# A change to a kernel

A Trainium2 kernel in raw Bass. Each change is traced through the code before it is run; then its result is given, and at the end why.

## The inputs

From the reference program:

~~~python
D_MODEL = 2048
BATCH = 1
SEQ = 256
DEPTH = 1
ATTN_HEAD_DIM = 64
D_ATTN = D_MODEL // 2
N_ATTN_HEADS = D_ATTN // ATTN_HEAD_DIM
ROT_DIM = ATTN_HEAD_DIM // 4
ROPE_THETA = 500000.0
DILATED_PATTERNS = ((128, 1), (512, 4), (2048, 16))
ATTN_BLOCK = 128
SSM_HEAD_DIM = 64
D_SSM = D_MODEL // 2
N_SSM_HEADS = D_SSM // SSM_HEAD_DIM
SSM_GROUPS = 4
SSM_STATE = 128
CONV_WIDTH = 4
SSD_CHUNK = 128
D_CONV = D_SSM + 2 * SSM_GROUPS * SSM_STATE
DT_MIN = 1e-3
DT_MAX = 1e-1
D_MIX = D_ATTN + D_SSM
D_IN = 3 * D_ATTN + D_SSM + D_CONV + N_SSM_HEADS
N_MEM = 256
N_CROSS_HEADS = 4
CROSS_HEAD_DIM = 128
D_CROSS = N_CROSS_HEADS * CROSS_HEAD_DIM
D_FF = 4 * D_MODEL
EPS = 1e-6
D_RNN = D_MODEL
RNN_BLOCKS = 16
RNN_BLOCK = D_RNN // RNN_BLOCKS
RNN_CONV = 4
LRU_C = 8.0
HEAD_DIM = 128
N_HEADS = D_MODEL // HEAD_DIM
N_KV_HEADS = 4
GROUP = N_HEADS // N_KV_HEADS
IDX_HEADS = 16
IDX_DIM = 64
TOPK_MAX = 256
Q_BLOCK = 128
ROPE_FRAC = 4
FFN_CONV = 3
LN_EPS = 1e-5
D_IN_2 = sum(SPLITS)
def setup_inputs(seed=0):
    out = dict(first_inputs(seed))
    for name, value in second_inputs(seed + 1).items():
        if name != "x":
            out[name + "_2"] = value
    return out
def setup_inputs(seed=0):
    import zlib
    import numpy as np
    out = dict(_drawn_inputs(seed))
    spreads = {}
    factors = {'g_cross': 6.183, 'g_mem': 4.419, 'g_cq': 4.916, 'g_ck': 6.498}
    for name, (base, spread) in spreads.items():
        noise = np.random.default_rng([zlib.crc32(name.encode()), seed]).standard_normal(out[name].shape)
        drawn = base * np.exp(spread * noise) if base else spread * noise
        out[name] = jnp.asarray(drawn.astype(out[name].dtype))
    for name, factor in factors.items():
        out[name] = (out[name] * factor).astype(out[name].dtype)
    return out
~~~

## The kernel

This version passes the check below. Parts that the changes do not touch are left out, as marked.

~~~python
from contextlib import ExitStack
import numpy as np
import concourse.bass as bass
from concourse import mybir
F32 = mybir.dt.float32
F32R = mybir.dt.float32r
I32 = mybir.dt.int32
ALU = mybir.AluOpType
ACT = mybir.ActivationFunctionType
AX_X = mybir.AxisListType.X
RAW = 5
RING = 4
# ... lines 13 to 33 left out
def col_layout():
    names = [("conv_w", 64), ("conv_b", 16), ("lru_ba", 16), ("lru_bi", 16), ("ffn_wg", 132), ("ffn_bg", 44),
# ... lines 36 to 38 left out
             ("ln1_b", 16), ("ffn_wu", 132), ("ffn_bu", 44), ("ln2_g", 16), ("ln2_b", 16)]
# ... lines 40 to 59 left out
def granules():
# ... lines 61 to 85 left out
    add("k2", 0, 8)
    add("v2", 0, 8)
    for job, n in (("q2", 4), ("xr", 4), ("gr", 4), ("rnn", 4), ("att", 4), ("w_out2", 4)):
        for c in range(n):
            add(job, c, 8)
    for r, (c0, n) in enumerate(ROUNDS):
        for c in range(c0, c0 + n):
            add("w_gate2", c, 8)
            add("w_lin2", c, 8)
        for c in range(4):
# ... lines 96 to 101 stand in the diff
ON_PE = {"norm_sum", "dt_rows", "dt_sums", "cb_pe", "xs_pe", "ssd_spread", "ssd_y", "ssm_sum",
         "ssm_spread", "qk_sum", "qk_spread", "qk_rot", "sm_qk", "sm_tr", "sm_av", "hn_sum", "hn_spread", "qi_rot",
         "kw_pe", "ix_qk", "lru_pe", "ln_mean", "ln_mrow", "ln_s1", "ln_s2", "ln_rows"}
class Bufs:
    def __init__(self, n, slots, wait):
        self.n, self.wait, self.load, self.booked, self.of, self.over = n, wait, [0] * slots, [], {}, {}
    def span(self, take, give):
        return range(take, max(give + self.wait, take + 1))
    def book(self, key, take, give, step, count):
        for t in self.span(take, give):
            self.load[t] += 1
            assert self.load[t] <= self.n, key
        self.booked.append((take, give, key, step, count))
# ... lines 115 to 121 left out
class Plan:
    def __init__(self):
# ... lines 124 to 137 left out
        for g in range(4, len(self.grans)):
            self.high_at.setdefault(self.slot[new - 1] + 3 if g == new + 3 else self.slot[g - 3], []).append(g)
            early, late = g - new in (2, 3), 4 <= g - new <= 8
            self.low_at.setdefault(self.slot[new - 1] + 3 if early else self.slot[g - 1 if late else g - 2], []).append(g)
        self.chunks = list(self.first)
        self.due, self.latest, self.count_of = {}, {}, {}
        self.T, self.P, self.B = Bufs(NT, self.slots, 1), Bufs(NP, self.slots, 1), Bufs(NB, self.slots, 0)
# ... lines 145 to 153 left out
    def chain(self, t, unit, steps, *bufs, apart=()):
        off = [0]
        for one, two in zip(steps, steps[1:]):
            off.append(off[-1] + (two not in ON_PE or one in ON_PE or two in apart))
        t = max([t] + [self.latest.get(step, 0) - o for step, o in zip(steps, off)])
        at = [(pool, key, off[steps.index(take)], steps.index(give)) for pool, key, take, give in bufs]
# ... lines 160 to 163 left out
        for pool, key, a, i in at:
            pool.book(key, t + a, t + off[i], steps[i], self.count_of[steps[i]])
# ... lines 166 to 176 left out
def norm_steps(P, n, sq):
    acc, add = None, 0
    for u, t in enumerate(sq):
# ... lines 180 to 186 left out
        else:
            was, add = add, max(t, add) + 1
            P.put(f"norm_add{n}", u, add)
            P.T.book(("norm", n, u), t, add, f"norm_add{n}", u)
# ... lines 191 to 193 left out
    end = P.chain(add + 2, n, ("norm_sum", "norm_rs", "norm_spread", "norm_row"),
                  (P.B, ("norm", n), "norm_sum", "norm_row"))
    for s in range(acc, add + 1):
        P.T.load[s] -= 1
    P.T.book(("norm", n, 0), acc, [t for t, x in P.due["norm_sum"].items() if n in x][0], "norm_sum", n + 1)
# ... lines 199 to 201 left out
def head_steps(P, u, t):
# ... lines 203 to 207 left out
    for H in heads(u):
        bufs += [(P.P, ("sm", H), "sm_max", "sm_tr"), (P.T, ("sm", H), "sm_copy", "sm_av"),
                 (P.B, ("sm_qk", H), "sm_qk", "sm_exp" if cross else "sm_max"),
                 (P.B, ("sm_tr", H), "sm_tr", "sm_copy"),
                 (P.B, ("sm_av", H), "sm_av", "co_l" if cross else "sm_out")]
    return P.chain(t, u, steps, *bufs, apart=("sm_tr",) if 4 <= u < 8 else ())
def ln_steps(P, l, job, c0, add, u0):
    e = [P.end(job, c0 + c) for c in range(4)]
    t = P.chain(e[0] + 3, l, ("ln_mean", "ln_mu", "ln_mrow", "ln_shiftrow"),
                (P.B, ("ln_mean", l), "ln_mean", "ln_shiftrow"))
# ... lines 218 to 221 left out
    for u in range(8):
# ... lines 223 to 225 left out
        if 1 <= u < 6:
            acc = max(acc, sq[u]) + 1
            P.put("ln_acc", (l, u), acc)
            P.T.book(("ln_sq", l, u), sq[u], acc, "ln_acc", 6 * l + u)
            if u == 1:
                one = acc
    P.put("ln_acc", (l, 6), acc + 1)
    s1 = max(acc + 3, e[3] - 1)
    late = max(s1 + 1, sq[7] + 1)
    P.put("ln_s1", l, s1)
    P.T.book(("ln_x", l), one, s1, "ln_s1", l + 1)
    P.T.book(("ln_sq", l, 0), sq[0], s1, "ln_s1", l + 1)
    for u in (6, 7):
        P.T.book(("ln_sq", l, u), sq[u], late, "ln_s2", l + 1)
    for i, step in enumerate(("ln_s2", "ln_stat", "ln_rows")):
        P.put(step, l, late + i)
    P.B.book(("ln_s", l), s1, late + 10, "ln_y", 16 * l + 16)
    for u in range(8):
        t = late + 3 + u
        end = t + 1 if l else t + 3
        P.put("ln_y", (l, u), t)
        if l == 0:
            P.put("ln_hi", u, t + 1)
            P.put("ln_lo", u, t + 1)
        P.put("ln_fin", (l, u), end)
        P.T.book(("ln_y", l, u), t, end, "ln_fin", 8 * l + u + 1)
def make_plan():
    P = Plan()
    E, T, B = P.end, P.T, P.B
    for f in range(8, 16, 2):
# ... lines 256 to 263 left out
    acs = P.chain(E("dt") + 1, 0, ("dt_copy", "dt_rows", "dt_x", "dt_exp", "dt_one", "dt_ln", "dt_end", "dt_sums",
                                   "dt_acs"),
                  (T, ("dt",), "dt_copy", "dt_rows"), (B, ("dt_rows",), "dt_rows", "dt_x"),
                  (B, ("dt_sums",), "dt_sums", "dt_acs"))
# ... lines 268 to 274 left out
    for j in range(8):
        t = E("qkqk"[j // 2], j // 4) + 1 + j % 2
        rope.append(P.chain(t, j, ("qk_scale", "qk_sq", "qk_sum", "qk_rs", "qk_wide", "qk_spread", "qk_gain", "qk_rot",
                                   "qk_rope"),
                            (T, ("qk", j), "qk_sq", "qk_rope"), (B, ("qk", j), "qk_sum", "qk_rope")))
# ... lines 280 to 282 left out
    for g in range(4):
        P.chain(conv + 1 + g, g, ("cb_pe", "cb_mask"), (B, ("cb", g), "cb_pe", "cb_mask"))
        xs = P.chain(max(acs, conv + 1) + g, g, ("xs_pe", "xs_mul"), (B, ("xs", g), "xs_pe", "xs_mul"))
    t = max(xs + 1, z0 + 1)
    for u in range(8):
        t = max(t, (z0, z0 + 1, z - 1, z)[u // 2] + 1)
        bufs = [(B, ("ssd_spread", u), "ssd_spread", "ssd_exp"), (T, ("ssd", u), "ssd_out", "ssd_out")]
        for h in (2 * u, 2 * u + 1):
            bufs += [(P.P, ("ssd", h), "ssd_exp", "ssd_y"), (B, ("ssd_y", h), "ssd_y", "ssd_out")]
        t = P.chain(t, u, ("ssd_spread", "ssd_exp", "ssd_mask", "ssd_y", "ssd_out"), *bufs) - 1
        if u % 2:
            ssm = P.chain(t + 4, u // 2, ("ssm_sq", "ssm_sum", "ssm_rs", "ssm_spread", "ssm_gain"),
                          (T, ("ssm", u // 2), "ssm_sq", "ssm_sum"), (B, ("ssm", u // 2), "ssm_sum", "ssm_gain"))
# ... lines 296 to 318 left out
    for u in range(4):
        P.chain(E(("w_ck", "w_cq")[u // 2]) + 1 + u % 2, u,
                ("hn_scale", "hn_sq", "hn_sum", "hn_rs", "hn_spread", "hn_gain"),
                (T, ("hn", u), "hn_sq", "hn_sum"), (B, ("hn", u), "hn_sum", "hn_gain"))
# ... lines 323 to 342 left out
    for u in range(4):
        qi = P.chain(E("qi", u // 2) + 1 + u % 2, u, ("qi_copy", "qi_rot", "qi_rope"),
                     (T, ("qi", u), "qi_rope", "qi_rope"), (B, ("qi", u), "qi_rot", "qi_rope"))
    P.chain(E("kiwi") + 1, 0, ("kw_copy", "kw_pe", "kw_wi", "kw_ki"), (T, ("kw",), "kw_copy", "kw_ki"),
            (B, ("kw_dup",), "kw_pe", "kw_ki"), (B, ("kw_tr",), "kw_pe", "kw_wi"))
    for u in range(8):
        bufs = []
        for h in (2 * u, 2 * u + 1):
            bufs += [(T, ("ix", h), "ix_relu", "ix_acc"), (B, ("ix", h), "ix_qk", "ix_relu")]
# ... lines 352 to 362 left out
    for u in range(8):
        t = E("gr", u // 2) + 1 + u % 2
        P.chain(t, u, ("gr_sq", "gr_poly", "gr_tanh", "gr_gelu"))
        T.book(("gr", u), t, t + 3 + GELU_WAIT[u], "gr_mul", u + 1)
# ... lines 367 to 372 left out
    for u in range(8):
        t = P.chain(E("xr", u // 2) + 1 + u % 2, u, ("xr_tap", "xr_taps"))
        steps = ("lru_pe", "lru_tanh", "lru_la", "lru_exp", "lru_m", "lru_sqrt", "lru_scan")
        t = P.chain(t + 2, u, steps, (B, ("lru", 2 * u), "lru_pe", "lru_tanh"), (B, ("lru", 2 * u + 1), "lru_pe", "lru_tanh"),
# ... lines 377 to 388 left out
        P.chain(max([s for s, x in P.due["at_mul"].items() if u in x][0], P.slot[P.first["att", 3] + u]) + 1, u,
                ("mg_hi", "mg_lo"))
    ln_steps(P, 0, "w_out2", 0, "add2", 0)
    for c in range(11):
        for b in range(2):
# ... lines 394 to 397 left out
            T.book(("gt", u), t, s + 2, "mu_mul", u + 1)
# ... lines 399 to 401 left out
    for bufs in (P.T, P.P, P.B):
        bufs.settle()
    return P
class Signals:
    def __init__(self, nc, ctx, plan):
        self.nc, self.ctx, self.plan, self.sems = nc, ctx, plan, {}
    def __getitem__(self, step):
        while step in SHARED:
            step = SHARED[step]
        if step not in self.sems:
            self.sems[step] = self.ctx.enter_context(self.nc.semaphore("s_" + step))
# ... lines 413 to 422 left out
    def wait_ge(self, sem, value):
        if self.seen.get(sem.name, 0) < value:
            self.seen[sem.name] = value
            self.e.wait_ge(sem, value)
# ... lines 427 to 435 left out
def two(x):
    return x.rearrange("p (a t) -> p a t", a=2)
def flat(x):
    return x.rearrange("p a t -> p (a t)")
def twice(x):
    return x.unsqueeze(1).to_broadcast([128, 2, 256])
def f32(x):
    return x.bitcast(F32)
def program(nc, A):
    CL, CN = cst_layout()
    VL, VN = col_layout()
    P = make_plan()
    ctx = ExitStack()
    with ctx:
# ... lines 450 to 455 left out
        stat = sb("stat", [128, 24])
        xT = sb("xT", [128, 16, 256])
# ... lines 458 to 461 left out
        rb = sb("rb", [128, 4, 256])
# ... lines 463 to 511 left out
        def V(name, i=0, n=1):
            a, _ = VL[name]
            return cols[:, a + i:a + i + n]
        def pair(x, u):
            return flat(x[:, 2 * u:2 * u + 2, :])
        def bank(job, c, b):
            return ps[2 * (P.chunks.index((job, c)) % 2) + b]
        def T(*key):
            return Ts[P.T.of[key]]
        def S(*key):
            return ps[4 + P.B.of[key]]
# ... lines 523 to 530 left out
        def free_S(on, *key):
            if P.B.over[key]:
                on.wait_ge(*s(*P.B.over[key]))
# ... lines 534 to 595 left out
        def sync(e):
# ... lines 597 to 601 left out
            for f in range(0, 16, 2):
                e.dma_start(xT[:, f:f + 2, :], A["xT"][:, f:f + 2, :]).then_inc(s[f"x{f // 2}"], 16)
# ... lines 604 to 612 left out
            for t in range(P.slots):
# ... lines 614 to 633 left out
                for l, u in P("ln_fin", t):
                    if l == 1:
                        on.wait_ge(*s("ln_fin", 8 + u + 1))
                        e.dma_start(A["out"][:, 2 * u:2 * u + 2, :], xT[:, 2 * u:2 * u + 2, :]).then_inc(s["out"], 16)
            on.wait_ge(s["out"], 128)
        def tensor(e):
# ... lines 640 to 644 left out
            def spread(out, col):
                return tr(out, col.to_broadcast([128, 128]))
# ... lines 647 to 726 left out
            def gran(g):
                job, c, k, n = P.grans[g]
                q = P.chunks.index((job, c))
# ... lines 730 to 769 left out
            def norm_sum(n):
                on.wait_ge(*s(f"norm_add{n}", NORM_PAIRS[n]))
                free_S(on, "norm", n)
                token_sums(S("norm", n), 0, T("norm", n, 0), 1, True).then_inc(s["norm_sum"], 1)
            def norm_spread(n):
                on.wait_ge(*s("norm_rs", n + 1))
                for k in range(2):
                    m = spread(S("norm", n)[:, 128 * k:128 * k + 128], rcol[:, 2 * n + k:2 * n + k + 1])
                m.then_inc(s["norm_spread"], 1)
            def dt_rows(_):
                on.wait_ge(*s("dt_copy", 1))
                free_S(on, "dt_rows")
# ... lines 782 to 784 left out
            def dt_sums(_):
                out, dta = S("dt_sums"), dts[:, 4, :]
                on.wait_ge(*s("dt_end", 1))
                free_S(on, "dt_sums")
# ... lines 789 to 791 left out
            def xs_pe(g):
                out = S("xs", g)
                on.wait_ge(*s("xbc_silu", g + 1))
                free_S(on, "xs", g)
# ... lines 796 to 800 left out
            def cb_pe(g):
                out = S("cb", g)
                on.wait_ge(*s("xbc_silu", 7 + g // 2))
                free_S(on, "cb", g)
                mm(out[:, 0:256], xbc[:, 8 + g, 0:128], xbc[:, 12 + g, :])
                mm(out[:, 256:384], xbc[:, 8 + g, 128:256], xbc[:, 12 + g, 128:256]).then_inc(s["cb_pe"], 1)
            def ssd_spread(u):
                out, acs = S("ssd_spread", u), dts[:, 5, :]
                on.wait_ge(*s("dt_acs", 1))
                free_S(on, "ssd_spread", u)
                for i in range(2):
                    for t in range(2):
                        a, h = 256 * i + 128 * t, 2 * u + i
                        m = spread(out[:, a:a + 128], acs[:, 16 * t + h:16 * t + h + 1])
                m.then_inc(s["ssd_spread"], 1)
            def ssd_y(u):
# ... lines 817 to 819 left out
                for h in two_heads:
                    free_S(on, "ssd_y", h)
# ... lines 822 to 826 left out
            def ssm_sum(g):
                on.wait_ge(*s("ssm_sq", g + 1))
                free_S(on, "ssm", g)
                token_sums(S("ssm", g), 0, T("ssm", g), 2, True).then_inc(s["ssm_sum"], 1)
            def ssm_spread(g):
                on.wait_ge(*s("ssm_rs", g + 1))
                for k in range(2):
                    m = spread(S("ssm", g)[:, 128 * k:128 * k + 128], root(1 + g)[:, k:k + 1])
                m.then_inc(s["ssm_spread"], 1)
            def qk_sum(j):
                out, sq = S("qk", j), T("qk", j)
                on.wait_ge(*s("qk_sq", j + 1))
                free_S(on, "qk", j)
# ... lines 840 to 855 left out
            def sm_qk(u):
# ... lines 857 to 862 left out
                for H in heads(u):
                    free_S(on, "sm_qk", H)
# ... lines 865 to 869 left out
            def sm_tr(u):
                on.wait_ge(*s("sm_norm", u + 1))
                for H in heads(u):
                    out, p, blocks, pos = S("sm_tr", H), Pt("sm", H), head(H)[3], 0
                    free_S(on, "sm_tr", H)
# ... lines 875 to 881 left out
            def sm_av(u):
# ... lines 883 to 889 left out
                for H in heads(u):
                    free_S(on, "sm_av", H)
# ... lines 892 to 897 left out
            def hn_sum(u):
                sq = T("hn", u)
                on.wait_ge(*s("hn_sq", u + 1))
                free_S(on, "hn", u)
# ... lines 902 to 904 left out
            def hn_spread(u):
                on.wait_ge(*s("hn_rs", u + 1))
                for n in range(4):
                    m = spread(S("hn", u)[:, n * 128:n * 128 + 128], root(5 + u)[:, n:n + 1])
                m.then_inc(s["hn_spread"], 1)
            def qi_rot(u):
                on.wait_ge(*s("qi_copy", u + 1))
                free_S(on, "qi", u)
                mm(S("qi", u)[:, :], C("rot64"), pair(qi, u)).then_inc(s["qi_rot"], 1)
            def kw_pe(_):
                kw, out, to = T("kw"), S("kw_dup"), S("kw_tr")
                on.wait_ge(*s("kw_copy", 1))
                free_S(on, "kw_dup")
                mm(out[:, 0:256], C("dup")[0:64, :], kw[0:64, 0:256])
                mm(out[:, 256:512], C("rotdup")[0:64, :], kw[0:64, 0:256])
                free_S(on, "kw_tr")
# ... lines 921 to 923 left out
            def ix_qk(u):
# ... lines 925 to 927 left out
                for h in two_heads:
                    free_S(on, "ix", h)
# ... lines 930 to 935 left out
            def lru_pe(u):
                for n in (2 * u, 2 * u + 1):
# ... lines 938 to 940 left out
                    free_S(on, "lru", n)
                    mm(out[:, 0:256], lw[:, n % 4, 0, :], xr[:, n, :])
                    mm(out[:, 256:512], lw[:, n % 4, 1, :], xr[:, n, :]).then_inc(s["lru_pe"], 1)
            def ln_mean(l):
                on.wait_ge(*(s("add2", 2) if l == 0 else s("add3", 18)))
                free_S(on, "ln_mean", l)
                token_sums(S("ln_mean", l), 0, flat(xT[:, 0:4, :]), 4, True).then_inc(s["ln_mean"], 1)
            def ln_mrow(l):
                on.wait_ge(*s("ln_mu", l + 1))
                for k in range(2):
                    m = spread(S("ln_mean", l)[:, 128 * k:128 * k + 128], stat[:, k:k + 1])
                m.then_inc(s["ln_mrow"], 1)
            def ln_s1(l):
                out = S("ln_s", l)
                on.wait_ge(*s("ln_acc", 6 * l + 6))
                free_S(on, "ln_s", l)
                token_sums(out, 0, T("ln_x", l), 1, True)
                token_sums(out, 2, T("ln_sq", l, 0), 1, False).then_inc(s["ln_s1"], 1)
            def ln_s2(l):
                out = S("ln_s", l)
                for u in (6, 7):
                    on.wait_ge(*(s("add2", u + 1) if l == 0 else s("add3", 17 + u)))
                    token_sums(out, 0, pair(xT, u), 2, False)
                for u in (6, 7):
                    on.wait_ge(*s("ln_sq", 8 * l + u + 1))
                    m = token_sums(out, 2, T("ln_sq", l, u), 2, False)
                m.then_inc(s["ln_s2"], 1)
                keep_busy(l, 4)
            def keep_busy(l, n):
                a, out = CL["ident"][0], bank(*(("w_down2", 10) if l else ("w_gate2", 0)), 0)
                for _ in range(n):
                    mm(out[:, 0:256], C("ones"), cst[:, a:a + 256])
            def ln_rows(l):
                on.wait_ge(*s("ln_stat", l + 1))
                for n, c in enumerate((8, 9, 10, 11)):
                    m = spread(S("ln_s", l)[:, 128 * n:128 * n + 128], stat[:, c:c + 1])
                m.then_inc(s["ln_rows"], 1)
                if l == 0:
                    keep_busy(l, 3)
            for t in range(P.slots):
                if t in P.at:
                    gran(P.at[t])
                if t == 0:
                    on.wait_ge(s["cst"], 16)
                for u in P("ln_rows", t):
                    ln_rows(u)
                for u in P("ln_s2", t):
                    ln_s2(u)
                for u in P("ln_s1", t):
                    ln_s1(u)
                for u in P("ln_mrow", t):
# ... lines 992 to 1038 left out
        def scalar(e):
            on = Waits(e)
            own = Tick(s["act"])
            def fn(out, x, func, **kw):
                return e.activation(out, x, func, **kw)
            def high(g):
# ... lines 1045 to 1047 left out
                fn(spots(WH, g), pieces(g), ACT.Copy).then_inc(s["hi"], 1)
            def gain_high(oh, to, src, gain, f):
                return fn(oh[:, to, :], src[:, f, :], ACT.Copy, scale=V(gain, f))
            def x_hi(f):
                on.wait_ge(s[f"x{f // 2}"], 16)
                for n in (f, f + 1):
                    gain_high(XH, n, xT, "g_mix", n).then_inc(s["x_hi"], 1)
            def norm_sq(n, u):
                x = (xT, qT, memT, xT, xT)[n]
# ... lines 1057 to 1068 left out
            def norm_row(n):
                on.wait_ge(*s("norm_spread", n + 1))
                fn(rb[:, NORM_ROW[n], :], S("norm", n)[:, 0:256], ACT.Copy).then_inc(s["norm_row"], 1)
            def xbc_tap(u):
# ... lines 1073 to 1075 left out
                for k in range(2):
                    f = 2 * u + k
                    m = fn(xbc[:, f, :], b[:, 256 * k:256 * k + 256], ACT.Identity, scale=V("conv_w", 48 + f),
                           bias=V("conv_b", f))
# ... lines 1080 to 1083 left out
            def dt_copy(_):
                free_T(on, "dt")
                on.wait_ge(s["gemm"], P.count("dt"))
                fn(T("dt")[0:16, 0:256], bank("dt", 0, 0)[0:16, 0:256], ACT.Copy).then_inc(s["dt_copy"], 1)
            def dt_exp(_):
                fn(dts[:, 6, 0:16], V("a_log", 0, 16), ACT.Exp)
# ... lines 1090 to 1094 left out
            def z_tanh(u):
                free_T(on, "z", u)
                on.wait_ge(*s("z_scale", u + 1))
                fn(T("z", u)[:, :], pair(zT, u), ACT.Tanh, scale=0.5).then_inc(s["z_tanh"], 1)
            def ssd_exp(u):
                y, acs = S("ssd_spread", u), dts[:, 5, :]
                on.wait_ge(*s("ssd_spread", u + 1))
                for h in (2 * u, 2 * u + 1):
                    p, a = Pt("ssd", h), 256 * (h % 2)
                    free_P(on, "ssd", h)
                    fn(p[:, 0:256], y[:, a:a + 256], ACT.Relu, scale=-1.0, bias=acs[:, h:h + 1])
                    m = fn(p[:, 256:384], y[:, a + 128:a + 256], ACT.Relu, scale=-1.0, bias=acs[:, 16 + h:17 + h])
                m.then_inc(*own.up())
                on.wait_ge(*own.now)
                for h in (2 * u, 2 * u + 1):
                    p = Pt("ssd", h)
                    m = fn(p[:, 0:384], p[:, 0:384], ACT.Exp, scale=-1.0)
# ... lines 1112 to 1116 left out
            def ms_hi(u):
                on.wait_ge(*s("ssm_gain", 4))
                fn(MH[:, 2 * u:2 * u + 2, :], zT[:, 2 * u:2 * u + 2, :], ACT.Copy).then_inc(s["ms_hi"], 1)
# ... lines 1120 to 1129 left out
            def qk_wide(j):
                on.wait_ge(*s("qk_rs", j + 1))
                fn(T("qk", j)[:, :].rearrange("p (c d) -> p c d", d=64),
                   root(5 + j % 4)[:, 0:8].unsqueeze(2).to_broadcast([128, 8, 64]), ACT.Copy).then_inc(s["qk_wide"], 1)
            def v_copy(u):
                c, t = u // 2, u % 2
                on.wait_ge(s["gemm"], P.count("v", c))
                fn(vR[:, t, c * 512:c * 512 + 512], bank("v", c, t)[:, :], ACT.Copy,
                   scale=rcol[:, t:t + 1]).then_inc(s["v_copy"], 1)
            def sm_exp(u):
                _, bias, sums, _ = sm_root(u)
                on.wait_ge(*s("sm_max", u + 1))
                for i, H in enumerate(heads(u)):
                    p = Pt("sm", H)
                    x = S("sm_qk", H) if 16 <= H < 20 else p
                    for t, (a, b) in enumerate(spans(H)):
                        c = 2 * i + t
                        m = fn(p[:, a:b], x[:, a:b], ACT.Exp, bias=bias[:, c:c + 1], scale=head_scale(H),
                               accum_out=sums[:, c:c + 1])
                m.then_inc(s["sm_exp"], 1)
            def sm_copy(u):
                on.wait_ge(*s("sm_tr", u + 1))
                for H in heads(u):
                    w = 128 * sum(head(H)[3])
                    free_T(on, "sm", H)
                    m = fn(T("sm", H)[:, 0:w], S("sm_tr", H)[:, 0:w], ACT.Copy)
                m.then_inc(s["sm_copy"], 1)
            def sm_out(u):
# ... lines 1158 to 1160 left out
                for H in heads(u):
                    m = fn(AH2[:, H - 16, :] if 16 <= H < 20 else head(H)[0], head_out(H), ACT.Copy)
# ... lines 1163 to 1168 left out
            def ca_hi(u):
                on.wait_ge(s["gemm"], P.count("v", 1) if u < 4 else P.count("w_out_a", 3))
                on.wait_ge(*s("adda", u + 1))
                gain_high(XH, (2 * u + 8) % 16, xT, "g_cross", 2 * u)
                gain_high(XH, (2 * u + 9) % 16, xT, "g_cross", 2 * u + 1).then_inc(s["ca_hi"], 1)
# ... lines 1174 to 1182 left out
            def cv_copy(t):
                on.wait_ge(s["gemm"], P.count("w_cv"))
                fn(cv[:, t, :], bank("w_cv", 0, t)[:, :], ACT.Copy, scale=rcol[:, 4 + t:5 + t]).then_inc(s["cv_copy"], 1)
            def ml_hi(u):
                on.wait_ge(*s("addc", u + 1))
                gain_high(XH, 2 * u, xT, "g_mlp", 2 * u)
                gain_high(XH, 2 * u + 1, xT, "g_mlp", 2 * u + 1).then_inc(s["ml_hi"], 1)
# ... lines 1190 to 1193 left out
            def up_hi(u):
# ... lines 1195 to 1197 left out
                fn(AH2[:, f:f + 2, :], two(T("up", u)), ACT.Copy).then_inc(s["up_hi"], 1)
            def x3_hi(u):
                on.wait_ge(s["gemm"], P.count("w_up", 15))
                on.wait_ge(*s("dn", 25 + u))
                fn(XH[:, 2 * u:2 * u + 2, :], xT[:, 2 * u:2 * u + 2, :], ACT.Copy).then_inc(s["x3_hi"], 1)
# ... lines 1203 to 1208 left out
            def qi_copy(u):
                on.wait_ge(s["gemm"], P.count("qi", u // 2))
                fn(pair(qi, u), bank("qi", u // 2, u % 2)[:, :], ACT.Copy).then_inc(s["qi_copy"], 1)
            def kw_copy(_):
                free_T(on, "kw")
                on.wait_ge(s["gemm"], P.count("kiwi"))
                fn(T("kw")[0:80, 0:256], bank("kiwi", 0, 0)[0:80, 0:256], ACT.Copy).then_inc(s["kw_copy"], 1)
            def kw_wi(_):
                on.wait_ge(*s("kw_pe", 1))
                x = S("kw_tr")[:, 0:160].rearrange("p (a n) -> p a n", a=2)[:, :, 64:80]
                fn(wi[:, :].rearrange("p (a n) -> p a n", a=2), x, ACT.Copy, scale=0.25).then_inc(s["kw_wi"], 1)
            def ix_relu(u):
                on.wait_ge(*s("ix_qk", u + 1))
                for h in (2 * u, 2 * u + 1):
                    free_T(on, "ix", h)
                    m = fn(T("ix", h)[:, 0:384], S("ix", h)[:, 0:384], ACT.Relu, scale=0.125)
                m.then_inc(s["ix_relu"], 1)
            def v2_copy(t):
                on.wait_ge(s["gemm"], P.count("v2"))
                fn(v2[:, t, :], bank("v2", 0, t)[:, :], ACT.Copy).then_inc(s["v2_copy"], 1)
            def xr_tap(u):
                b = bank("xr", u // 2, u % 2)
                on.wait_ge(s["gemm"], P.count("xr", u // 2))
                for k in range(2):
                    f = 2 * u + k
                    m = fn(xr[:, f, :], b[:, 256 * k:256 * k + 256], ACT.Identity, scale=V("rnn_w", 48 + f),
                           bias=V("rnn_b", f))
                m.then_inc(s["xr_tap"], 1)
            def lru_tanh(u):
                for n in (2 * u, 2 * u + 1):
# ... lines 1239 to 1241 left out
                    fn(y[:, 0:256], x[:, 0:256], ACT.Tanh, scale=0.5, bias=V("lru_ba", n))
                    m = fn(y[:, 256:512], x[:, 256:512], ACT.Tanh, scale=0.5, bias=V("lru_bi", n))
                m.then_inc(s["lru_tanh"], 1)
            def lru_exp(u):
# ... lines 1246 to 1249 left out
                for n in (2 * u, 2 * u + 1):
                    a, y = T("lru_g", n), T("lru_y", n)
                    fn(a[:, 0:256], y[:, 0:256], ACT.Exp, scale=2.0)
                    m = fn(y[:, 0:256], y[:, 0:256], ACT.Exp)
                m.then_inc(s["lru_exp"], 1)
            def lru_sqrt(u):
                on.wait_ge(*s("lru_m", u + 1))
                for n in (2 * u, 2 * u + 1):
                    y = T("lru_y", n)
                    m = fn(y[:, 256:512], y[:, 256:512], ACT.Sqrt, scale=-0.25)
# ... lines 1260 to 1264 left out
            def gr_tanh(u):
                b = T("gr", u)
                on.wait_ge(*s("gr_poly", u + 1))
                fn(b[:, :], b[:, :], ACT.Tanh, scale=float(np.sqrt(2.0 / np.pi))).then_inc(s["gr_tanh"], 1)
            def rn_tanh(u):
                free_T(on, "rn", u)
                on.wait_ge(s["gemm"], P.count("rnn", u // 2))
                fn(T("rn", u)[:, :], bank("rnn", u // 2, u % 2)[:, :], ACT.Tanh, scale=0.5).then_inc(s["rn_tanh"], 1)
            def at_tanh(u):
                free_T(on, "at", u)
                on.wait_ge(s["gemm"], P.count("att", u // 2))
                fn(T("at", u)[:, :], bank("att", u // 2, u % 2)[:, :], ACT.Tanh, scale=0.5).then_inc(s["at_tanh"], 1)
            def mg_hi(u):
                on.wait_ge(s["gemm"], P.first["att", 3] + u + 1)
                on.wait_ge(*s("at_mul", u + 1))
                fn(XH[:, 2 * u:2 * u + 2, :], xr[:, 2 * u:2 * u + 2, :], ACT.Copy, scale=0.5).then_inc(s["mg_hi"], 1)
            def ln_shiftrow(l):
                on.wait_ge(*s("ln_mrow", l + 1))
                fn(rb[:, 2, :], S("ln_mean", l)[:, 0:256], ACT.Copy).then_inc(s["ln_shiftrow"], 1)
            def ln_sq(l, u):
                free_T(on, "ln_sq", l, u)
                on.wait_ge(*(s("add2", u + 1) if l == 0 else s("add3", 17 + u)))
                on.wait_ge(*s("ln_shift", 8 * l + u + 1))
                fn(T("ln_sq", l, u)[:, :], pair(xT, u), ACT.Square).then_inc(s["ln_sq"], 1)
            def ln_hi(u):
                y = T("ln_y", 0, u)
                on.wait_ge(s["gemm"], P.count("w_out2", 3))
                for n in range(2):
                    f = 2 * u + n
                    on.wait_ge(*s("ln_y", f + 1))
# ... lines 1295 to 1300 stand in the diff
                    f = 2 * u + n
                    on.wait_ge(*s("ln_y", 16 * l + f + 1))
                    m = fn(xT[:, f, :], y[:, 256 * n:256 * n + 256], ACT.Identity, bias=V(("ln1_b", "ln2_b")[l], f))
                m.then_inc(s["ln_fin"], 1)
            def gt_tap(u):
                x, y = bank("w_gate2", u // 2, u % 2), T("gt", u)
                free_T(on, "gt", u)
                on.wait_ge(s["gemm"], P.count("w_gate2", u // 2))
                for k in range(2):
                    f = 2 * u + k
                    m = fn(y[:, 256 * k:256 * k + 256], x[:, 256 * k:256 * k + 256], ACT.Identity,
                           scale=V("ffn_wg", 88 + f), bias=V("ffn_bg", f))
# ... lines 1313 to 1317 left out
            def mu_tap(u):
# ... lines 1319 to 1321 left out
                for k in range(2):
                    f = 2 * u + k
                    m = fn(y[:, 256 * k:256 * k + 256], x[:, 256 * k:256 * k + 256], ACT.Identity,
                           scale=V("ffn_wu", 88 + f), bias=V("ffn_bu", f))
                m.then_inc(s["mu_tap"], 1)
            def mu_hi(u):
# ... lines 1328 to 1332 left out
                fn(AH4[:, f:f + 2, :], two(T("mu", u)), ACT.Copy).then_inc(s["mu_hi"], 1)
# ... lines 1334 to 1337 left out
            for t in range(P.slots):
# ... lines 1339 to 1344 left out
                for l, u in P("ln_fin", t):
                    ln_fin(l, u)
# ... lines 1347 to 1447 left out
        def gpsimd(e):
# ... lines 1449 to 1460 left out
                m.then_inc(s[f"norm_add{n}"], 1)
            def ln_acc(l, u):
                x, q = T("ln_x", l), T("ln_sq", l, 0)
                if u > 1:
                    on.wait_ge(*s("ln_acc", 6 * l + u - 1))
                if u == 6:
                    add(x[:, 0:256], x[:, 0:256], x[:, 256:512])
                    add(q[:, 0:256], q[:, 0:256], q[:, 256:512]).then_inc(s["ln_acc"], 1)
                    return
                on.wait_ge(*s("ln_sq", 8 * l + u + 1))
                if u == 1:
# ... lines 1472 to 1483 stand in the diff
            def tt(out, a, b, op):
                return e.tensor_tensor(out, a, b, op)
            def ts(out, a, s1, s2, op0, op1=None):
                if op1 is None:
                    return e.tensor_scalar(out, a, s1, None, op0)
                return e.tensor_scalar(out, a, s1, s2, op0, op1)
            def stt(out, a, x, b, op0, op1):
                return e.scalar_tensor_tensor(out=out, in0=a, scalar=x, in1=b, op0=op0, op1=op1)
            def low(g):
                on.wait_ge(s["hi"], g + 1)
                tt(spots(WL, g), pieces(g), f32(spots(WH, g)), ALU.subtract).then_inc(s["lo"], 1)
            def gain_low(oh, ol, to, src, gain, f):
                return stt(ol[:, to, :], src[:, f, :], V(gain, f), f32(oh[:, to, :]), ALU.mult, ALU.subtract)
            def pair_low(oh, ol, f, src):
                return tt(ol[:, f:f + 2, :], src, f32(oh[:, f:f + 2, :]), ALU.subtract)
            def x_lo(f):
                for n in (f, f + 1):
                    on.wait_ge(s["x_hi"], n + 1)
                    gain_low(XH, XL, n, xT, "g_mix", n).then_inc(s["x_lo"], 1)
# ... lines 1503 to 1506 left out
            def rsqrt(out, src, n, scale, eps):
                v, q = root(0)[:, 0:n], root(0)[:, 8:8 + n]
                ts(v, src, scale, eps, ALU.mult, ALU.add).then_inc(*own.up())
# ... lines 1510 to 1547 left out
            def xbc_scale(u):
# ... lines 1549 to 1551 left out
                tt(two(T("xbc", u)), two(bank("xbc", u // 2, u % 2)), twice(rb[:, 0, :]), ALU.mult).then_inc(s["xbc_scale"], 1)
            def xbc_taps(u):
                on.wait_ge(*s("xbc_tap", u + 1))
                taps = [[V("conv_w", w * 16 + 2 * u + k) for w in range(4)] for k in range(2)]
# ... lines 1556 to 1573 left out
            def dt_x(_):
# ... lines 1575 to 1577 left out
                for t in range(2):
                    m = stt(x[:, 16 * t:16 * t + 16], S("dt_rows")[:, 16 * t:16 * t + 16], rcol[:, t:t + 1],
                            V("dt_bias", 0, 16), ALU.mult, ALU.add)
# ... lines 1581 to 1612 left out
            def z_scale(u):
                on.wait_ge(s["gemm"], P.count("z", u // 2))
                tt(zT[:, 2 * u:2 * u + 2, :], two(bank("z", u // 2, u % 2)), twice(rb[:, 0, :]), ALU.mult).then_inc(
# ... lines 1616 to 1626 left out
            def ssd_out(u):
# ... lines 1628 to 1630 left out
                for h in (2 * u, 2 * u + 1):
                    o = slice(64 * (h % 2), 64 * (h % 2) + 64)
                    stt(b[o, :], xbc[o, u, :], V("d_skip", u)[o, :], S("ssd_y", h)[o, 0:256], ALU.mult,
# ... lines 1634 to 1640 left out
            def ssm_gain(g):
                on.wait_ge(*s("ssm_spread", g + 1))
                for f in (2 * g, 2 * g + 1):
                    m = stt(zT[:, f, :], zT[:, f, :], V("g_ssm_out", f), S("ssm", g)[:, 0:256], ALU.mult, ALU.mult)
# ... lines 1645 to 1681 left out
            def qk_scale(j):
                x, p = qk_of(j)
                on.wait_ge(s["gemm"], P.count("qk"[j // 2 % 2], j // 4))
                tt(x[:, 2 * p:2 * p + 2, :], two(bank("qk"[j // 2 % 2], j // 4, j % 2)), twice(rb[:, 0, :]),
# ... lines 1686 to 1689 left out
            def qk_gain(j):
                x = pair(*qk_of(j))
                on.wait_ge(*s("qk_spread", j + 1))
                stt(x, x, V(("g_q", "g_k")[j // 2 % 2]), S("qk", j)[:, :], ALU.mult, ALU.mult).then_inc(s["qk_gain"], 1)
            def rotate(x, p, b, turned, cos, sin):
                x = x[:, 2 * p:2 * p + 2, :]
                tt(two(b), two(turned), twice(sin), ALU.mult)
                tt(x, x, twice(cos), ALU.mult).then_inc(*own.up())
                on.wait_ge(*own.now)
                return tt(x, x, two(b), ALU.add)
# ... lines 1700 to 1705 left out
            def sm_max(u):
                most, bias, _, _ = sm_root(u)
# ... lines 1708 to 1722 left out
                ts(bias, most, -head_scale(H), None, ALU.mult).then_inc(s["sm_max"], 1)
# ... lines 1724 to 1741 left out
            def adds(u):
                on.wait_ge(s["gemm"], P.count("w_out_s", u // 2))
                tt(pair(xT, u), pair(xT, u), bank("w_out_s", u // 2, u % 2)[:, :], ALU.add).then_inc(s["adds"], 1)
            def add_scaled(u, b, x, row):
                tt(two(b), two(x), twice(row), ALU.mult).then_inc(*own.up())
                on.wait_ge(*own.now)
                return tt(pair(xT, u), pair(xT, u), b[:, :], ALU.add)
            def adda(u):
# ... lines 1750 to 1752 left out
                add_scaled(u, T("adda", u), bank("w_out_a", u // 2, u % 2), rb[:, 1, :]).then_inc(s["adda"], 1)
            def ca_lo(u):
                on.wait_ge(*s("ca_hi", u + 1))
                gain_low(XH, XL, (2 * u + 8) % 16, xT, "g_cross", 2 * u)
                gain_low(XH, XL, (2 * u + 9) % 16, xT, "g_cross", 2 * u + 1).then_inc(s["ca_lo"], 1)
# ... lines 1758 to 1761 left out
            def hn_scale(u):
# ... lines 1763 to 1766 left out
                tt(x[:, 2 * p:2 * p + 2, :], two(bank(job, 0, p)), twice(rb[:, n, :]), ALU.mult).then_inc(s["hn_scale"], 1)
# ... lines 1768 to 1770 left out
            def hn_gain(u):
                x = pair((ck, cq)[u // 2], u % 2)
                on.wait_ge(*s("hn_spread", u + 1))
                stt(x, x, V(("g_ck", "g_cq")[u // 2]), S("hn", u)[:, :], ALU.mult, ALU.mult).then_inc(s["hn_gain"], 1)
            def addc(u):
                on.wait_ge(s["gemm"], P.count("w_co", u // 2))
                tt(pair(xT, u), pair(xT, u), bank("w_co", u // 2, u % 2)[:, :], ALU.add).then_inc(s["addc"], 1)
            def ml_lo(u):
                on.wait_ge(*s("ml_hi", u + 1))
                gain_low(XH, XL, 2 * u, xT, "g_mlp", 2 * u)
                gain_low(XH, XL, 2 * u + 1, xT, "g_mlp", 2 * u + 1).then_inc(s["ml_lo"], 1)
# ... lines 1782 to 1785 left out
            def up_lo(u):
                on.wait_ge(*s("up_hi", u + 1))
                pair_low(AH2, AL2, 2 * (u % 8), two(T("up", u))).then_inc(s["up_lo"], 1)
            def dn(u):
# ... lines 1790 to 1792 left out
                add_scaled(u % 8, T("dn", u), bank("w_down", u // 2, u % 2), rb[:, 0, :]).then_inc(s["dn"], 1)
            def x3_lo(u):
                on.wait_ge(*s("x3_hi", u + 1))
                pair_low(XH, XL, 2 * u, xT[:, 2 * u:2 * u + 2, :]).then_inc(s["x3_lo"], 1)
            def lam_x(_):
                on.wait_ge(*s("mem_lo", 8))
                ts(sps[:, 0, :], V("lru_lam", 0, 16), -1.0, None, ALU.mult).then_inc(*own.up())
# ... lines 1800 to 1825 left out
            rows = ((0, 128), (128, 384))
            def ix_acc(u):
# ... lines 1828 to 1831 left out
                for h in (2 * u, 2 * u + 1):
                    if h % 2:
                        on.wait_ge(*own.now)
                    for t, (a, b) in enumerate(rows):
# ... lines 1836 to 1846 left out
            def tk_round(i):
                on.wait_ge(*(s("tk_round", i) if i else s("tk_start", 1)))
                for t, (a, b) in enumerate(rows):
# ... lines 1850 to 1852 left out
                for t, (a, b) in enumerate(rows):
# ... lines 1854 to 1862 left out
            def rq(u):
                x, p, job, c = (k2, u, "k2", 0) if u < 2 else (q2, u - 2, "q2", u // 2 - 1)
                y, b, to = two(bank(job, c, u % 2)), two(T("rq", u)), x[:, 2 * p:2 * p + 2, :]
# ... lines 1866 to 1870 left out
                tt(to, y, twice(tab[:, 0, :]), ALU.mult).then_inc(*own.up())
                on.wait_ge(*own.now)
                tt(to[0:64, :, :], to[0:64, :, :], b[0:64, :, :], ALU.add).then_inc(s["rq"], 1)
            def xr_taps(u):
                on.wait_ge(*s("xr_tap", u + 1))
                taps = [[V("rnn_w", w * 16 + 2 * u + k) for w in range(4)] for k in range(2)]
# ... lines 1877 to 1933 left out
            def ln_mu(l):
                on.wait_ge(*s("ln_mean", l + 1))
                ts(stat[:, 0:2], S("ln_mean", l)[:, 0:2], 1.0 / 512, None, ALU.mult).then_inc(s["ln_mu"], 1)
            def ln_shift(l, u):
                x = xT[:, 2 * u:2 * u + 2, :]
                on.wait_ge(*s("ln_shiftrow", l + 1))
                if u < 2 or l == 1:
                    m = tt(x, x, twice(rb[:, 2, :]), ALU.subtract)
                else:
                    m = stt(x, x, ALPHA, twice(rb[:, 2, :]), ALU.mult, ALU.subtract)
                m.then_inc(s["ln_shift"], 1)
            def add2(u):
                x, b = pair(xT, u), bank("w_out2", u // 2, u % 2)[:, :]
# ... lines 1947 to 1953 left out
            def ln_stat(l):
                x = S("ln_s", l)
                d, v, rs, m, q = (stat[:, 4 + 2 * n:6 + 2 * n] for n in range(5))
                on.wait_ge(*s("ln_s2", l + 1))
                ts(q, x[:, 0:2], 1.0 / 2048, None, ALU.mult).then_inc(*own.up())
                ts(d, x[:, 0:2], -1.0 / 2048, None, ALU.mult).then_inc(*own.up())
                ts(m, x[:, 2:4], 1.0 / 2048, LN_EPS, ALU.mult, ALU.add).then_inc(*own.up())
                on.wait_ge(*own.now)
                for k in range(2):
                    stt(v[:, k:k + 1], d[:, k:k + 1], q[:, k:k + 1], m[:, k:k + 1], ALU.mult, ALU.add).then_inc(*own.up())
                root_of(rs, v, q).then_inc(*own.up())
                on.wait_ge(*own.now)
                tt(m, d, rs, ALU.mult).then_inc(s["ln_stat"], 1)
            def ln_y(l, u):
# ... lines 1968 to 1973 stand in the diff
                    stt(y[n], xT[:, f, :], V(g, f), rows[:, 0:256], ALU.mult, ALU.mult).then_inc(*own.up())
                    done.append(own.now)
                for n in range(2):
                    f = 2 * u + n
                    on.wait_ge(*done[n])
                    stt(y[n], rows[:, 256:512], V(g, f), y[n], ALU.mult, ALU.add).then_inc(s["ln_y"], 1)
            def ln_lo(u):
                y = halves_of(T("ln_y", 0, u))
                for n in range(2):
                    f = 2 * u + n
                    on.wait_ge(*s("ln_hi", f + 1))
                    m = stt(XL[:, f, :], y[n], V("ln1_b", f), f32(XH[:, f, :]), ALU.add, ALU.subtract)
                m.then_inc(s["ln_lo"], 1)
            def gt_taps(u):
                on.wait_ge(*s("gt_tap", u + 1))
                taps = [[V("ffn_wg", w * 44 + 2 * u + k) for w in range(3)] for k in range(2)]
# ... lines 1990 to 1994 left out
            def mu_taps(u):
                on.wait_ge(*s("mu_tap", u + 1))
                taps = [[V("ffn_wu", w * 44 + 2 * u + k) for w in range(3)] for k in range(2)]
# ... lines 1998 to 2003 left out
            def mu_lo(u):
                on.wait_ge(*s("mu_hi", u + 1))
                pair_low(AH4, AL4, 2 * (u - 2 * ROUNDS[u // 8][0]), two(T("mu", u))).then_inc(s["mu_lo"], 1)
            def add3(u):
                x, b = pair(xT, u % 8), bank("w_down2", u // 2, u % 2)[:, :]
                on.wait_ge(s["gemm"], P.count("w_down2", u // 2))
                if u < 8:
                    on.wait_ge(*s("ln_fin", u + 1))
# ... lines 2012 to 2021 left out
            for t in range(P.slots):
# ... lines 2023 to 2028 left out
                for l, u in P("ln_y", t):
                    ln_y(l, u)
# ... lines 2031 to 2237 left out
def kernel(**inputs):
# ... lines 2239 to 2241 left out
    I = {k: np.asarray(v) for k, v in inputs.items()}
# ... lines 2243 to 2255 left out
    parts = {
# ... lines 2257 to 2264 left out
        "ffn_bg": col(fb[0:5632]), "ffn_bu": col(fb[5632:]), "ln2_g": col(I["ln2_g_2"]), "ln2_b": col(I["ln2_b_2"]),
    }
    VL, _ = col_layout()
# ... lines 2268 to 2273 left out
    arrays = {
        "xT": feat(I["x"][0]), "memT": feat(I["mem"][0]), "pos": np.ascontiguousarray(I["positions"]),
# ... lines 2276 to 2294 left out
~~~

## The check

Each version is built for the chip and then run in the instruction-level simulator with its race detector on. The run must end, and the outputs must be finite and agree with the reference within bounds. A version can fail by a data race, a semaphore race, a deadlock, NaN or inf, wrong values, a read of memory that it has not written, or a refusal by the build. The simulator fills memory that was never written with NaN and refuses most reads of bytes that still belong to an earlier tile.

## Change 1, to the kernel above

~~~diff
--- before.py
+++ after.py
@@ -96,6 +96,7 @@
             add("w_down2", 4 * r + c, 2 * n)
     return out
 KIWI = ((0, 12), (12, 4))
+LAST_ON_POOL = (1, 3, 5)
 PAUSE = {("w_co", 0, 0): 9, ("w_co", 0, 1): 1, ("w_gate2", 0, 0): 7}
 TAIL = 18
 GELU_WAIT = (4, 4, 2, 2, 0, 0, 0, 0)
@@ -1295,6 +1296,16 @@
                     fn(XH[:, f, :], y[:, 256 * n:256 * n + 256], ACT.Identity, bias=V("ln1_b", f)).then_inc(s["ln_hi"], 1)
             def ln_fin(l, u):
                 y = T("ln_y", l, u)
+                if l and u == 0:
+                    on.wait_ge(*s("ln_rows", 2))
+                    fn(rb[:, 3, :], S("ln_s", 1)[:, 256:512], ACT.Copy).then_inc(s["ln_meanrow"], 1)
+                if l and u in LAST_ON_POOL:
+                    on.wait_ge(s["ln_sub"], LAST_ON_POOL.index(u) + 1)
+                    for n in range(2):
+                        f = 2 * u + n
+                        m = fn(xT[:, f, :], y[:, 256 * n:256 * n + 256], ACT.Identity, scale=V("ln2_g", f), bias=V("ln2_b", f))
+                    m.then_inc(s["ln_fin"], 1)
+                    return
                 if l == 0:
                     on.wait_ge(*s("ln_lo", u + 1))
                 for n in range(2):
@@ -1472,12 +1483,20 @@
                     free_T(on, "ln_x", l)
                 add(x[:, :], pair(xT, 0) if u == 1 else x[:, :], pair(xT, u))
                 add(q[:, :], q[:, :], T("ln_sq", l, u)[:, :]).then_inc(s["ln_acc"], 1)
+            def ln_sub(u):
+                y = two(T("ln_y", 1, u))
+                on.wait_ge(s["ln_meanrow"], 1)
+                on.wait_ge(*s("ln_y", 16 + 2 * u + 2))
+                e.tensor_tensor(y, y, twice(rb[:, 3, :]), ALU.add).then_inc(s["ln_sub"], 1)
             for t in range(P.slots):
                 for n in range(5):
                     for u in P(f"norm_add{n}", t):
                         norm_add(n, u)
                 for l, u in P("ln_acc", t):
                     ln_acc(l, u)
+                for l, u in P("ln_y", t):
+                    if l and u in LAST_ON_POOL:
+                        ln_sub(u)
         def vector(e):
             on = Waits(e)
             own = Tick(s["dve"])
@@ -1968,6 +1987,9 @@
                 g, rows, y = ("ln1_g", "ln2_g")[l], S("ln_s", l), halves_of(T("ln_y", l, u))
                 free_T(on, "ln_y", l, u)
                 on.wait_ge(*s("ln_rows", l + 1))
+                if l and u in LAST_ON_POOL:
+                    tt(two(T("ln_y", l, u)), xT[:, 2 * u:2 * u + 2, :], twice(rows[:, 0:256]), ALU.mult).then_inc(s["ln_y"], 2)
+                    return
                 done = []
                 for n in range(2):
                     f = 2 * u + n
~~~

### Trace

1. The diff, hunk by hunk.
 - `LAST_ON_POOL = (1, 3, 5)`: a new constant.
 - Scalar `ln_fin`: at l = 1, u = 0 it copies `S("ln_s", 1)[:, 256:512]` (PSUM) into `rb[:, 3, :]` and increments `ln_meanrow`. For u in 1, 3, 5 it waits on `ln_sub`, then applies scale `ln2_g` and bias `ln2_b` into `xT`.
 - GpSimd: new `ln_sub(u)` adds `rb[:, 3, :]` onto `T("ln_y", 1, u)` in place, called from the slot loop under `P("ln_y", t)`.
 - Vector `ln_y`: for l = 1 and those u, one `tt` multiplies an xT pair by `rows[:, 0:256]`, with `then_inc(s["ln_y"], 2)`, then returns.

2. Arithmetic. In `ln_stat`, `stat[:, 4 + 2 * n:6 + 2 * n]` gives d at 4:6, v at 6:8, rs at 8:10, m at 10:12. `tt(m, d, rs, ALU.mult)` with d = -sum/2048 makes m = -mean·rs. `ln_rows` spreads columns 8, 9, 10, 11 into four 128-column blocks, so bank columns 0:256 hold rs and 256:512 hold -mean·rs. The old route is x·g·rs + m·g, then + b. The new one is (x·rs + m)·g + b. Despite the name `ln_sub`, the ADD is right because m is already negative. Values agree up to rounding.

3. Counts on `ln_y`. Layer 0 gives 16. At l = 1, u = 0 increments twice: 18. Does u = 1 give 20? Yes, by its single +2, and `ln_sub(1)` waits 16 + 2 + 2 = 20. At u = 2, `ln_fin` waits 16 + 4 + 1 = 21 and then 22, which are the increments after 20. At u = 5 `ln_sub` waits 28; u = 7 ends at 32. The booked release count `16 * l + 16` = 32 is still reached. No wait sits at an odd value inside a +2. The Trainium skill's overview speaks of compute semaphores incrementing by 1; whether the builder refuses a 2 on an engine instruction is not printed, so this stays a small doubt.

4. Counts on the new semaphores. `ln_meanrow` has one increment, waited at 1. `ln_sub` has one per u in 1, 3, 5; the waits are `LAST_ON_POOL.index(u) + 1` = 1, 2, 3, and GpSimd issues them in slot order. `Signals.__getitem__` creates a semaphore for an unseen name: `self.sems[step] = self.ctx.enter_context(...)`. The lines defining `SHARED` are left out, but a name invented here would be its own entry unless listed there. Raw `s["ln_sub"]` needs no plan count.

5. Can the engines stall each other for ever? `ln_y(1, u)` stands at slot late + 3 + u and `ln_fin(1, u)` one slot later. `ln_meanrow` needs only `s("ln_rows", 2)`, which the tensor engine raises after `ln_stat`. Then `ln_sub(1)` needs `ln_y` at 20, from Vector, and `ln_fin(1, 1)` needs `ln_sub`. Vector's `ln_y(1, u)` calls `free_T`, which depends on earlier `ln_fin`-type releases only. GpSimd's remaining layer work, `ln_acc(1, 6)`, comes in an earlier slot than `ln_y`, since s1 is at least acc + 3. No cycle.

6. The y tile. `T("ln_y", 1, u)` is booked from t to t + 1 with release `ln_fin` at 8 + u + 1. Vector writes it and reaches 20; GpSimd waits 20 and rewrites it; Scalar waits `ln_sub` and reads it. The later `ln_fin` increment releases it after the last reader. The overwrite of `xT` in `ln_fin(1, 1)` follows Vector's read of the same pair through `ln_y`, then `ln_sub`. Output DMAs wait `s("ln_fin", 8 + u + 1)`; the count is unchanged at one per u.

7. `rb[:, 3, :]` has shape [128, 256] inside `sb("rb", [128, 4, 256])`. `norm_row` writes `rb[:, NORM_ROW[n], :]` and `hn_scale` reads `rb[:, n, :]`; these precede layer norm 2 by far, and the copy follows `ln_rows` 2, hence Vector's `ln_stat`. The printed layer-norm steps use row 2 only. The users in left-out lines cannot be seen. The bytes are written by Scalar before `ln_sub` reads them, under `on.wait_ge(s["ln_meanrow"], 1)`.

8. Operand legality. The Vector `tt` has one PSUM input (`twice(rows[:, 0:256])`) and one SBUF input, within the Trainium skill's limit of one PSUM tensor input. `ln_sub` on GpSimd touches only SBUF, which is the reason for the copy. `ACT.Identity` with column scale and bias has the form `gt_tap` uses.

9. The PSUM bank itself: who reads `S("ln_s", 1)` once `ln_rows` reaches 2? It is a single bank, `ps[4 + P.B.of[key]]`. Vector: `ln_y(1, 0)` runs `on.wait_ge(*s("ln_rows", l + 1))`, then `stt(y[n], xT[:, f, :], V(g, f), rows[:, 0:256], ...)` and `stt(y[n], rows[:, 256:512], ...)`, and goes on to u = 1 with `rows[:, 0:256]`. Scalar: `ln_fin(1, 0)` now begins with `on.wait_ge(*s("ln_rows", 2))` and at once reads `S("ln_s", 1)[:, 256:512]`.
 Is there a wait on `ln_y` in front of that copy? The diff places it ahead of the loop holding `on.wait_ge(*s("ln_y", 16 * l + f + 1))`, so no. Does Scalar's earlier work order it? `ln_sq(1, 7)` precedes `ln_rows`, and nothing before `ln_fin(1, 0)` waits on a layer-2 `ln_y`. Slots only set issue order within each queue; they do not hold one engine for another.
 Both engines are therefore released by the same increment, and both read all 128 partitions of one bank. Vector's first two multiplies and the Scalar copy can overlap, and no semaphore separates the copy from Vector's later reads at u = 1, 2 either.

10. Does read against read matter? The Trainium skill's PSUM page says that a bank × quadrant must not be accessed by two engines at once, a ScalarE read with a VectorE read included, even at disjoint columns; the hardware raises a collision and colliding reads return wrong data. Before the change Scalar did not touch this bank at all in `ln_fin`. The comparable printed Scalar read, `ln_shiftrow` on `ln_mean`, sits behind `ln_mrow`, which follows Vector's `ln_mu` read, so that pair is ordered. Here the order is missing.

11. Release of the bank: `P.B.book(("ln_s", l), ..., "ln_y", ...)` does not count the Scalar reader. For l = 1 the printed plan shows no later tenant, so this adds no second fault.

12. Weighing. Values, counts, tile lifetimes and queue order hold. The one printed defect is the unordered Scalar copy against Vector's `ln_y` reads in the `ln_s` bank, released by the same `ln_rows` count, so it is met on practically any schedule. Lesser doubts are the increment of 2 and whether the check counts two reads as a bank conflict. The forecast is a PSUM bank conflict, reported as a data race.

Verdict before the run: it fails with a data race (chance of passing: 38 in 100).

### Result

The version failed with a data race.

~~~text
PsumBankConflict: PSUM bank conflict (core 0): Activation READ(ps5) and the earlier DVE READ(ps5) both use PSUM bank 5, partitions 0-31, and nothing orders them: the earlier instruction is DVE instruction #2584 and engine Activation is only synchronized with DVE instructions through #2582.
Prior Instruction I-35245 : DVE TensorScalarPtr out=[dt.float32@T3_set+256:[[512, 128], [1, 256]]] in=[dt.float32@xT_set+256:[[4096, 128], [1, 256]], dt.float32@cols_set+717:[[748, 128], [1, 1]], dt.float32@ps5_set:[[512, 128], [1, 256]]] op0=AluOpType.mult reverse0=False op1=AluOpType.mult reverse1=False apply_transpose=False is_tensor_scalar_addr=False is_scalar_tensor_tensor=True is_tensor_tensor_scan=False negate_second_output=False  update:S[s_dve]++1
Current Instruction I-30385 : ACT Activation wait:S[s_ln_rows]>=2 out=[dt.float32@rb_set+768:[[1024, 128], [1, 256]]] in=[dt.float32@ps5_set+256:[[512, 128], [1, 256]], 0, 1, 0] func=ActivationFunctionType.Copy  update:S[s_ln_meanrow]++1
~~~

## Trying a fix

Step 9 found this: DVE #2584 is `ln_y(1, 0)`'s second gain multiply on ps5, and the Activation read is `ln_fin(1, 0)`'s copy, with DVE synchronized only through #2582. The copy must be ordered against earlier and later Vector reads; moving it into Vector's queue supplies both.

~~~diff
--- before.py
+++ after.py
@@ -1297,7 +1297,4 @@
             def ln_fin(l, u):
                 y = T("ln_y", l, u)
-                if l and u == 0:
-                    on.wait_ge(*s("ln_rows", 2))
-                    fn(rb[:, 3, :], S("ln_s", 1)[:, 256:512], ACT.Copy).then_inc(s["ln_meanrow"], 1)
                 if l and u in LAST_ON_POOL:
                     on.wait_ge(s["ln_sub"], LAST_ON_POOL.index(u) + 1)
@@ -1988,4 +1985,6 @@
                 free_T(on, "ln_y", l, u)
                 on.wait_ge(*s("ln_rows", l + 1))
+                if l and u == 0:
+                    ts(rb[:, 3, :], rows[:, 256:512], 1.0, None, ALU.mult).then_inc(s["ln_meanrow"], 1)
                 if l and u in LAST_ON_POOL:
                     tt(two(T("ln_y", l, u)), xT[:, 2 * u:2 * u + 2, :], twice(rows[:, 0:256]), ALU.mult).then_inc(s["ln_y"], 2)
~~~

After `ln_rows` reaches 2, only Vector reads ps5, so no second engine can meet it there. `ln_meanrow` still rises once, before `ln_sub(1)` needs it, and multiplying by 1.0 keeps the values. The risks are an unseen user of `rb[:, 3, :]` on another engine and a later fault, such as the increment of 2, that the stop concealed. Both look small, so a pass is likely. Chance of passing: 85 in 100.

The patched version passed the check.

The run confirms that, with the copy of `rows[:, 256:512]` in Vector's queue, the check finds no unordered pair in bank 5 and no later fault, the increment of 2 included; the patched version was not run on a chip. The patch cures the fault. It takes the copy from the Scalar engine: Vector takes on one more 256-column instruction ahead of its first layer-2 multiply in `ln_y`. `ln_sub` and the Scalar scale and bias stay.

## Why change 1 failed

The deciding rule is in the message and in the Trainium skill's PSUM page: two engines may not use one bank × quadrant unordered, reads against reads and disjoint columns included. By that page's measurements colliding readers mostly get wrong data, so a chip could be harmed too if the two reads overlap (this kernel was not run on one).

Before the change, the final multiplies and adds of `ln_y` were the printed reads of that tile after `ln_rows`, all on Vector, and the Scalar `ln_fin` read only the SBUF tile `T("ln_y", l, u)`. Queue order on one engine was enough.

The trace in hindsight. Step 9 found the pair and step 10 the rule; both agree with the message. Step 9's clause that no semaphore separates the copy from Vector's reads at u = 1, 2 rests in part on `free_T`, which is left out: if `T("ln_y", 1, 2)` took the buffer of `T("ln_y", 1, 0)`, its wait on `ln_fin` would put that read after the copy. The pair at u = 0 does not depend on this. Step 5 overreaches: "depends on earlier `ln_fin`-type releases only". The printed T bookings are also released by `ln_acc`, `ln_s1`, `ln_s2`, `mu_mul` and others, and `free_T` is left out, so the predecessor is not shown. Its finding of no deadlock was not contradicted by the patched version.

The checker does count two reads as a conflict, which settles the doubt in step 12. The doubt in steps 3 and 12 about an increment of 2 is settled for build and simulator, since the patched version keeps `then_inc(s["ln_y"], 2)`. Step 4 leaned on the unprinted `SHARED`; the message shows `s_ln_meanrow` under its own name. Step 7 rested partly on unseen users of row 3; the passing run reported no conflict there with Vector as the writer.

To carry over. When a change gives a second engine an access to a PSUM tile, look for something that orders it against every access of the first engine to the same bank and quadrant, reads of disjoint columns included. A wait that only shows the writer to be done, and that releases both readers alike, does not order the two reads.
